# Final stage of the kernel reworked: the post-norm scale and the residual add move to the token-major side, with per-token sums of squares, separate transposes and new semaphores

A Trainium2 kernel in raw Bass, reviewed for correctness before it was run.

## The reference

~~~python
import math
import jax
import jax.numpy as jnp
from jax import lax
import numpy as np
D_MODEL = 2048
BATCH = 1
SEQ = 512
DEPTH = 2
DEC_BATCH = 8
DEC_SEQ = 1
PAST_LEN = 512
PAGE_SIZE = 128
N_META = 16
NORM_EPS = 1e-6
POOL_WIDTH = D_MODEL // 2
POOL_WINDOWS = (2, 4, 8, 16)
POOL_GROUP = POOL_WIDTH // len(POOL_WINDOWS)
POOL_CTX = max(POOL_WINDOWS) - 1
ATTN_WIDTH = D_MODEL // 2
DA_HEADS = 8
DA_VDIM = ATTN_WIDTH // DA_HEADS
DA_QKDIM = DA_VDIM // 2
DA_SCALE = DA_QKDIM ** -0.5
ROT_DIM = DA_QKDIM // 4
ROPE_THETA = 500000.0
LAMBDA_INIT = 0.8 - 0.6 * math.exp(-0.3 * 0)
Q_BLOCK = 128
EVEN_SPLITS = [POOL_WIDTH, 2 * POOL_WIDTH, 2 * POOL_WIDTH + ATTN_WIDTH,
               2 * POOL_WIDTH + 2 * ATTN_WIDTH, 2 * POOL_WIDTH + 3 * ATTN_WIDTH]
EVEN_IN = 2 * POOL_WIDTH + 4 * ATTN_WIDTH
GLA_HEADS = 4
GLA_KW = D_MODEL // 2
GLA_VW = D_MODEL
GLA_KDIM = GLA_KW // GLA_HEADS
GLA_VDIM = GLA_VW // GLA_HEADS
GLA_RANK = 16
GLA_TAU = 16.0
GLA_CHUNK = 64
ODD_SPLITS = [GLA_KW, 2 * GLA_KW, 2 * GLA_KW + GLA_VW, 2 * GLA_KW + 2 * GLA_VW]
ODD_IN = 2 * GLA_KW + 2 * GLA_VW + GLA_RANK
kernel_name = 'meta_pool_diffattn_gla_decode_step'
def rms_norm(x, g):
    xf = x.astype(jnp.float32)
    y = xf * lax.rsqrt(jnp.mean(xf * xf, axis=-1, keepdims=True) + NORM_EPS)
    return (y * g.astype(jnp.float32)).astype(x.dtype)
def partial_rope(x, positions):
    half = ROT_DIM // 2
    inv = jnp.power(ROPE_THETA, -jnp.arange(half, dtype=jnp.float32) * 2.0 / ROT_DIM)
    ang = positions.astype(jnp.float32)[:, None] * inv[None, :]
    cos = jnp.cos(ang)[None, :, None, None, :]
    sin = jnp.sin(ang)[None, :, None, None, :]
    xf = x.astype(jnp.float32)
    x1 = xf[..., :half]
    x2 = xf[..., half:ROT_DIM]
    out = jnp.concatenate([x1 * cos - x2 * sin, x2 * cos + x1 * sin, xf[..., ROT_DIM:]], axis=-1)
    return out.astype(x.dtype)
def multiscale_pool(u, prev, positions):
    T = u.shape[1]
    ext = jnp.concatenate([prev.astype(u.dtype), u], axis=1)
    cs = jnp.cumsum(ext.astype(jnp.float32), axis=1)
    cs = jnp.pad(cs, ((0, 0), (1, 0), (0, 0)))
    means = []
    for gi, w in enumerate(POOL_WINDOWS):
        c0, c1 = gi * POOL_GROUP, (gi + 1) * POOL_GROUP
        hi = cs[:, POOL_CTX + 1:POOL_CTX + 1 + T, c0:c1]
        lo = cs[:, POOL_CTX + 1 - w:POOL_CTX + 1 - w + T, c0:c1]
        cnt = jnp.minimum(w, positions + 1).astype(jnp.float32)
        means.append((hi - lo) / cnt[None, :, None])
    mean = jnp.concatenate(means, axis=-1)
    return (mean - u.astype(jnp.float32)).astype(u.dtype), ext[:, -POOL_CTX:]
def diff_attn_prompt(q, k, v, lam):
    B, L = q.shape[0], q.shape[1]
    n_blk = -(-L // Q_BLOCK)
    pad = n_blk * Q_BLOCK - L
    qb = jnp.pad(q, ((0, 0), (0, pad), (0, 0), (0, 0), (0, 0)))
    qb = qb.reshape(B, n_blk, Q_BLOCK, DA_HEADS, 2, DA_QKDIM).transpose(1, 0, 2, 3, 4, 5)
    starts = jnp.arange(n_blk, dtype=jnp.int32) * Q_BLOCK
    key_pos = jnp.arange(L, dtype=jnp.int32)
    def block(args):
        q_blk, start = args
        q_pos = start + jnp.arange(Q_BLOCK, dtype=jnp.int32)
        s = jnp.einsum('bqhmd,bkhmd->bhmqk', q_blk, k).astype(jnp.float32) * DA_SCALE
        s = jnp.where(key_pos[None, :] <= q_pos[:, None], s, -jnp.inf)
        p = jax.nn.softmax(s, axis=-1)
        pd = p[:, :, 0] - lam * p[:, :, 1]
        return jnp.einsum('bhqk,bkhe->bqhe', pd.astype(v.dtype), v)
    o = lax.map(block, (qb, starts))
    return o.transpose(1, 0, 2, 3, 4).reshape(B, n_blk * Q_BLOCK, DA_HEADS, DA_VDIM)[:, :L]
def diff_attn_sample(q, k, v, k_past, v_past, lam):
    S = q.shape[1]
    P = k_past.shape[1]
    s_past = jnp.einsum('bqhmd,bkhmd->bhmqk', q, k_past).astype(jnp.float32)
    s_new = jnp.einsum('bqhmd,bkhmd->bhmqk', q, k).astype(jnp.float32)
    s_new = jnp.where(jnp.tril(jnp.ones((S, S), dtype=bool)), s_new, -jnp.inf)
    p = jax.nn.softmax(jnp.concatenate([s_past, s_new], axis=-1) * DA_SCALE, axis=-1)
    pd = (p[:, :, 0] - lam * p[:, :, 1]).astype(v.dtype)
    return (jnp.einsum('bhqk,bkhe->bqhe', pd[..., :P], v_past)
            + jnp.einsum('bhqk,bkhe->bqhe', pd[..., P:], v))
def even_layer(h, positions, pool_prev, kv_past, pre_g, post_g, w_in, pool_w, pool_scale,
               lq1, lk1, lq2, lk2, subln_g, w_out):
    B, T, _ = h.shape
    z = rms_norm(h, pre_g) @ w_in
    u, pool_gate, q, k, v, attn_gate = jnp.split(z, EVEN_SPLITS, axis=-1)
    d, pool_state = multiscale_pool(u, pool_prev, positions)
    pool_out = jnp.einsum('btgc,gcd->btgd', d.reshape(B, T, len(POOL_WINDOWS), POOL_GROUP), pool_w)
    pool_out = pool_out.reshape(B, T, POOL_WIDTH) * pool_scale
    q = partial_rope(q.reshape(B, T, DA_HEADS, 2, DA_QKDIM), positions)
    k = partial_rope(k.reshape(B, T, DA_HEADS, 2, DA_QKDIM), positions)
    v = v.reshape(B, T, DA_HEADS, DA_VDIM)
    lam = (jnp.exp(jnp.sum(lq1.astype(jnp.float32) * lk1.astype(jnp.float32)))
           - jnp.exp(jnp.sum(lq2.astype(jnp.float32) * lk2.astype(jnp.float32))) + LAMBDA_INIT)
    if kv_past is None:
        o = diff_attn_prompt(q, k, v, lam)
    else:
        o = diff_attn_sample(q, k, v, kv_past[0], kv_past[1], lam)
    o = rms_norm(o, subln_g) * (1.0 - LAMBDA_INIT)
    mix = jnp.concatenate([pool_out * jax.nn.silu(pool_gate),
                           o.reshape(B, T, ATTN_WIDTH) * jax.nn.silu(attn_gate)], axis=-1)
    h = h + rms_norm(mix @ w_out, post_g)
    return h, k.reshape(B, T, DA_HEADS, 2 * DA_QKDIM), v, pool_state
def gla_scan(q, k, v, g, s0, chunk):
    B, T = q.shape[0], q.shape[1]
    n = T // chunk
    def to_chunks(a):
        return a.reshape(B, n, chunk, GLA_HEADS, a.shape[-1]).transpose(1, 0, 3, 2, 4)
    causal = jnp.tril(jnp.ones((chunk, chunk), dtype=bool))[:, :, None]
    def step(state, xs):
        qc, kc, vc, gc = xs
        b = jnp.cumsum(gc, axis=2)
        o_inter = jnp.einsum('bhtd,bhde->bhte', qc * jnp.exp(b), state)
        decay = jnp.exp(jnp.where(causal, b[:, :, :, None, :] - b[:, :, None, :, :], -jnp.inf))
        scores = jnp.einsum('bhtsd,bhsd->bhts', qc[:, :, :, None, :] * decay, kc)
        o = o_inter + jnp.einsum('bhts,bhse->bhte', scores, vc)
        b_last = b[:, :, -1:, :]
        state = (jnp.exp(b_last[:, :, 0, :])[..., None] * state
                 + jnp.einsum('bhsd,bhse->bhde', kc * jnp.exp(b_last - b), vc))
        return state, o
    state, o = lax.scan(step, s0.astype(jnp.float32),
                        (to_chunks(q), to_chunks(k), to_chunks(v), to_chunks(g)))
    o = o.transpose(1, 0, 3, 2, 4).reshape(B, T, GLA_HEADS, GLA_VDIM)
    return o, state
def odd_layer(h, s0, has_meta, pre_g, post_g, w_in, wa2, ba, norm_g, w_out):
    B, T, _ = h.shape
    z = rms_norm(h, pre_g) @ w_in
    q, k, v, gate, lr = jnp.split(z, ODD_SPLITS, axis=-1)
    q = q.reshape(B, T, GLA_HEADS, GLA_KDIM) * (GLA_KDIM ** -0.5)
    k = k.reshape(B, T, GLA_HEADS, GLA_KDIM)
    v = v.reshape(B, T, GLA_HEADS, GLA_VDIM)
    g = jax.nn.log_sigmoid((lr @ wa2 + ba).astype(jnp.float32)) / GLA_TAU
    g = g.reshape(B, T, GLA_HEADS, GLA_KDIM)
    if has_meta:
        o_m, st = gla_scan(q[:, :N_META], k[:, :N_META], v[:, :N_META], g[:, :N_META], s0, N_META)
        o_r, st = gla_scan(q[:, N_META:], k[:, N_META:], v[:, N_META:], g[:, N_META:], st, GLA_CHUNK)
        o = jnp.concatenate([o_m, o_r], axis=1)
    else:
        o, st = gla_scan(q, k, v, g, s0, T)
    o = rms_norm(o.astype(h.dtype), norm_g).reshape(B, T, GLA_VW) * jax.nn.silu(gate)
    h = h + rms_norm(o @ w_out, post_g)
    return h, st
def setup_inputs(seed: int = 0) -> dict:
    key = jax.random.key(seed)
    ks = jax.random.split(key, 32)
    f32 = jnp.float32
    n_pages = PAST_LEN // PAGE_SIZE
    n_used = DEC_BATCH * n_pages
    n_phys = n_used + max(1, n_used // 4)
    nrm = lambda i, shape, s: jax.random.normal(ks[i], shape, f32) * s
    gain = lambda i, n: 1.0 + 0.02 * jax.random.normal(ks[i], (n,), f32)
    page_table = jax.random.permutation(ks[6], n_phys)[:n_used].reshape(DEC_BATCH, n_pages).astype(jnp.int32)
    return {
        'x_prompt': nrm(0, (BATCH, SEQ, D_MODEL), 1.0),
        'x_sample': nrm(1, (DEC_BATCH, DEC_SEQ, D_MODEL), 1.0),
        'cache_k': nrm(2, (n_phys, PAGE_SIZE, DA_HEADS, 2 * DA_QKDIM), 1.0),
        'cache_v': nrm(3, (n_phys, PAGE_SIZE, DA_HEADS, DA_VDIM), 1.0),
        'state_pool': nrm(4, (DEC_BATCH, POOL_CTX, POOL_WIDTH), 1.0),
        'state_gla': nrm(5, (DEC_BATCH, GLA_HEADS, GLA_KDIM, GLA_VDIM), 1.0),
        'page_table': page_table,
        'meta_tokens': nrm(7, (N_META, D_MODEL), 1.0),
        'pre_norm_0': gain(8, D_MODEL),
        'post_norm_0': gain(9, D_MODEL),
        'w_in_0': nrm(10, (D_MODEL, EVEN_IN), D_MODEL ** -0.5),
        'pool_w_0': nrm(11, (len(POOL_WINDOWS), POOL_GROUP, POOL_GROUP), POOL_GROUP ** -0.5),
        'pool_scale_0': gain(12, POOL_WIDTH),
        'lambda_q1_0': nrm(13, (DA_QKDIM,), 0.1),
        'lambda_k1_0': nrm(14, (DA_QKDIM,), 0.1),
        'lambda_q2_0': nrm(15, (DA_QKDIM,), 0.1),
        'lambda_k2_0': nrm(16, (DA_QKDIM,), 0.1),
        'subln_0': gain(17, DA_VDIM),
        'w_out_0': nrm(18, (POOL_WIDTH + ATTN_WIDTH, D_MODEL), (POOL_WIDTH + ATTN_WIDTH) ** -0.5),
        'pre_norm_1': gain(19, D_MODEL),
        'post_norm_1': gain(20, D_MODEL),
        'w_in_1': nrm(21, (D_MODEL, ODD_IN), D_MODEL ** -0.5),
        'gla_wa2_1': nrm(22, (GLA_RANK, GLA_KW), GLA_RANK ** -0.5),
        'gla_ba_1': nrm(23, (GLA_KW,), 0.01),
        'gla_norm_1': gain(24, GLA_VDIM),
        'w_out_1': nrm(25, (GLA_VW, D_MODEL), GLA_VW ** -0.5),
    }
def reference(x_prompt, x_sample, cache_k, cache_v, state_pool, state_gla, page_table, meta_tokens,
              pre_norm_0, post_norm_0, w_in_0, pool_w_0, pool_scale_0, lambda_q1_0, lambda_k1_0,
              lambda_q2_0, lambda_k2_0, subln_0, w_out_0,
              pre_norm_1, post_norm_1, w_in_1, gla_wa2_1, gla_ba_1, gla_norm_1, w_out_1):
    B = x_prompt.shape[0]
    Bd, S = x_sample.shape[0], x_sample.shape[1]
    meta = jnp.broadcast_to(meta_tokens[None].astype(x_prompt.dtype), (B, N_META, D_MODEL))
    h_p = jnp.concatenate([meta, x_prompt], axis=1)
    L = h_p.shape[1]
    pos_p = jnp.arange(L, dtype=jnp.int32)
    pos_s = PAST_LEN + jnp.arange(S, dtype=jnp.int32)
    n_pages = page_table.shape[1]
    k_past = cache_k[page_table].reshape(Bd, n_pages * PAGE_SIZE, DA_HEADS, 2, DA_QKDIM)
    v_past = cache_v[page_table].reshape(Bd, n_pages * PAGE_SIZE, DA_HEADS, DA_VDIM)
    h_s = x_sample
    for layer in range(DEPTH):
        if layer % 2 == 0:
            pool_zero = jnp.zeros((B, POOL_CTX, POOL_WIDTH), h_p.dtype)
            h_p, k_new_p, v_new_p, pool_new_p = even_layer(
                h_p, pos_p, pool_zero, None, pre_norm_0, post_norm_0, w_in_0, pool_w_0, pool_scale_0,
                lambda_q1_0, lambda_k1_0, lambda_q2_0, lambda_k2_0, subln_0, w_out_0)
            h_s, k_new_s, v_new_s, pool_new_s = even_layer(
                h_s, pos_s, state_pool, (k_past, v_past), pre_norm_0, post_norm_0, w_in_0, pool_w_0,
                pool_scale_0, lambda_q1_0, lambda_k1_0, lambda_q2_0, lambda_k2_0, subln_0, w_out_0)
        else:
            s_zero = jnp.zeros((B, GLA_HEADS, GLA_KDIM, GLA_VDIM), jnp.float32)
            h_p, gla_new_p = odd_layer(h_p, s_zero, True, pre_norm_1, post_norm_1, w_in_1,
                                       gla_wa2_1, gla_ba_1, gla_norm_1, w_out_1)
            h_s, gla_new_s = odd_layer(h_s, state_gla, False, pre_norm_1, post_norm_1, w_in_1,
                                       gla_wa2_1, gla_ba_1, gla_norm_1, w_out_1)
    gla_new_p = gla_new_p.astype(state_gla.dtype)
    gla_new_s = gla_new_s.astype(state_gla.dtype)
    return (h_p[:, N_META:], h_s, k_new_p, v_new_p, pool_new_p, gla_new_p,
            k_new_s, v_new_s, pool_new_s, gla_new_s)
_drawn_inputs = setup_inputs
def setup_inputs(seed=0):
    import zlib
    import numpy as np
    out = dict(_drawn_inputs(seed))
    spreads = {}
    factors = {'post_norm_0': 2.733,
     'pool_scale_0': 3.887,
     'subln_0': 4.21,
     'post_norm_1': 4.969,
     'gla_ba_1': 8.0,
     'gla_norm_1': 5.005}
    for name, (base, spread) in spreads.items():
        noise = np.random.default_rng([zlib.crc32(name.encode()), seed]).standard_normal(out[name].shape)
        drawn = base * np.exp(spread * noise) if base else spread * noise
        out[name] = jnp.asarray(drawn.astype(out[name].dtype))
    for name, factor in factors.items():
        out[name] = (out[name] * factor).astype(out[name].dtype)
    return out
~~~

## The kernel before

This version passed the check below.

Parts that the change does not touch are left out, as marked.

~~~python
from contextlib import ExitStack
import numpy as np
import concourse.bass as bass
from concourse import mybir
F32 = mybir.dt.float32
F32R = mybir.dt.float32r
I32 = mybir.dt.int32
ALU = mybir.AluOpType
ACT = mybir.ActivationFunctionType
AX = mybir.AxisListType
P = 128
D = 2048
KT = D // P
HC = KT // 2
META, SEQ, NB = 16, 512, 8
TP = META + SEQ
T = TP + NB
TH = T // 2
TT = 4
TAIL = TP - TT * P
TB = T - TT * P
EPS = 1e-6
NH, PAIRS = 8, 4
PAGE, NPG = 128, 4
SCALE = 64 ** -0.5
LAM_INIT = 0.2
CTX = 15
GH, GK, GV, RANK, TAU = 4, 256, 512, 16, 16.0
SUB = 32
PRE0, POST0, PRE1, POST1, PSC, BA, GN, SUBG, SUBG8 = 0, 16, 32, 48, 64, 72, 80, 84, 85
C_U, C_PG, C_Q, C_K, C_V, C_AG = (1024 * i for i in range(6))
G_Q, G_K, G_V, G_G, G_LR = 0, 1024, 2048, 4096, 6144
KOFF = [0, 32, 96, 192]
KLEN = 320
PHYS = 40
RESULT_DVE = [16, 18]
RESULT_ACT = [i for i in range(20) if i not in RESULT_DVE]
TILE_ORDER = [0, 4, 1, 2, 3]
SS_COLS = [(0, TP // 2), (TP // 2, TP), (TP, T)]
class Signal:
    def __init__(self, sem, phases, by=1):
        self.sem, self.by, self.start, self.names, start = sem, by, {}, {}, 0
        for phase, names, times in phases:
            self.start[phase], self.names[phase] = start, list(names)
            start += len(names) * times
    def at(self, phase, name, i=0):
        names = self.names[phase]
        return self.sem, (i * len(names) + (self.start[phase] + names.index(name) + 1)) * self.by
    def before(self, phase, name, i=0):
        names = self.names[phase]
        return self.sem, (i * len(names) + (self.start[phase] + names.index(name))) * self.by
KB = 4
KEY_FETCH = {12: [0, 1], 13: [2, 3], 16: [4], 17: [5, 6], 18: [7]}
QUERY_FETCH = {14: [0, 1, 2, 3], 16: [4], 17: [5, 6], 18: [7]}
VALUE_FETCH = {19: [0, 1], 20: [2, 3], 23: [4, 5, 6, 7]}
KEY_SUM = {11: [0], 12: [1], 13: [2, 3], 14: [4, 5], 15: [6, 7]}
PAIR_TILES = ["qA", "kA", "qB", "kB", "vA", "gA", "vB", "gB", "u0", "u1", "p0", "p1"]
PAIR_PLAN = {
# ... lines 59 to 65 left out
HEAD_LINKS = 14
PAIR_LINKS_ACT, HEAD_LINKS_ACT = 8, 12
HEAD_TILES = ["v0", "v1", "v2", "v3", "q0", "q1", "k0", "k1", "g0", "g1", "g2", "g3"]
HEAD_PLAN = {
# ... lines 70 to 74 left out
PAIR_OPS = [x for s in range(24) for x in PAIR_PLAN.get(s, "").split()]
HEAD_OPS = [x for s in range(24) for x in HEAD_PLAN.get(s, "").split()]
PAIR_JOBS = [x for x in PAIR_OPS if x not in [f"S{t}{h}" for t in range(5) for h in "AB"]]
HEAD_JOBS = [x for x in HEAD_OPS if x[0] != "B"]
JOBS = {"pair": PAIR_JOBS, "head": HEAD_JOBS}
BY_ACT = {"pair": [j for j in PAIR_JOBS if j[:2] in ("KT", "VT", "SS", "UT", "SN")],
          "head": [j for j in HEAD_JOBS if j[:2] in ("VT", "OC", "SS")]}
BY_DVE = {p: [j for j in JOBS[p] if j not in BY_ACT[p]] for p in JOBS}
ATTN = [f"{t}A" for t in range(5)] + ["0B", "1B", "s"] + [f"{t}B" for t in range(2, 5)]
SCORES = [x for x in ATTN if x != "s"]
N_OUT0 = len(PAIR_TILES) * PAIRS
N_LR = N_OUT0 + KT
N_HEAD = N_LR + 1
N_OUT1 = N_HEAD + len(HEAD_TILES) * GH
X_SPLIT = {"in0": 0, "out0": KT, "in1": 2 * KT, "out1": 3 * KT}
X_ORDER = {"in0": list(range(KT)), "out0": [0, 1, 2, 3, 4, 5, 8, 9, 10, 11, 12, 13, 6, 14, 15, 7],
# ... lines 91 to 124 left out
def build(nc, A, O, n_both, n_first, n_second):
    y_prompt, y_sample, k_prompt, v_prompt, pool_prompt, gla_prompt, k_sample, v_sample, pool_sample, gla_sample = O
    ctx = ExitStack()
    with ctx:
        def sb(name, shape, dt=F32, where=ctx):
            return where.enter_context(nc.sbuf_tensor(name, shape, dt))
        def sem(name):
            return ctx.enter_context(nc.semaphore(name))
        h_dram = nc.dram_tensor("h_residual", [2, KT, P, T], F32, kind="Internal").ap()
        q_dram = nc.dram_tensor("q_sample_rows", [PAIRS, NB, 2 * P], F32, kind="Internal").ap()
        sn_dram = nc.dram_tensor("new_key_scores", [PAIRS, NB, 4], F32, kind="Internal").ap()
        vs_dram = nc.dram_tensor("v_sample_rows", [GH, NB, GV], F32, kind="Internal").ap()
# ... lines 137 to 152 left out
        proj = [ctx.enter_context(nc.psum_tensor(f"proj{i}", [P, 2, 512], F32)) for i in range(2)]
        score = ctx.enter_context(nc.psum_tensor("score", [P, 1024], F32))
        scratch = [ctx.enter_context(nc.psum_tensor(f"scratch{i}", [P, 512], F32)) for i in range(2)]
        banks = [proj[0][:, 0, :], proj[0][:, 1, :], proj[1][:, 0, :], proj[1][:, 1, :],
                 score[:, 0:512], score[:, 512:1024], scratch[0][:], scratch[1][:]]
        s_const, s_rows = sem("s_const"), sem("s_rows")
        s_tok, s_diag = sem("s_tok"), sem("s_diag")
        s_xin = [sem(f"s_xin{i}") for i in range(5)]
        s_xt = sem("s_xt")
        s_xd, s_xa = sem("s_xd"), sem("s_xa")
        s_raw = [sem("s_raw0"), sem("s_raw1")]
        s_hi, s_lo = sem("s_hi"), sem("s_lo")
        s_tile = sem("s_tile")
        s_evac = sem("s_evac")
        s_xhi, s_x = sem("s_xhi"), sem("s_x")
        s_sq, s_acc = sem("s_sq"), sem("s_acc")
        s_ss, s_rstd = sem("s_ss"), sem("s_rstd")
        s_hst, s_hld = sem("s_hst"), sem("s_hld")
        s_yt, s_hn = sem("s_yt"), sem("s_hn")
        s_yout = [sem("s_yout"), sem("s_yout_first")]
        s_fT, s_fd2, s_fa2 = sem("s_fT"), sem("s_fd2"), sem("s_fa2")
        s_lam, s_v = sem("s_lam"), sem("s_v")
        s_a, s_vc = sem("s_a"), sem("s_vc")
        s_full = sem("s_full")
        s_fd, s_fa = sem("s_fd"), sem("s_fa")
        s_store = sem("s_store")
        full = Signal(s_full, [("pair", PAIR_JOBS, PAIRS), ("head", HEAD_JOBS, GH)])
        free_d = Signal(s_fd, [("credit", "ab", 1), ("pair", BY_DVE["pair"], PAIRS), ("head", BY_DVE["head"], GH)])
        free_a = Signal(s_fa, [("credit", "ab", 1), ("pair", BY_ACT["pair"], PAIRS), ("head", BY_ACT["head"], GH)])
        def freed(phase, job, i):
            return (free_a if job in BY_ACT[phase] else free_d).at(phase, job, i)
        def freed_back(phase, job, i):
            sig = free_a if job in BY_ACT[phase] else free_d
            names = sig.names[phase]
            return sig.sem, i * len(names) + (sig.start[phase] + names.index(job) + 1 - len(names))
        def bank_of(phase, job):
            return scratch[JOBS[phase].index(job) % 2]
        class Chain:
            def __init__(self, sem, eng):
# ... lines 192 to 321 left out
        w_in0, w_out0, w_in1, w_out1 = A["w_in_0"], A["w_out_0"], A["w_in_1"], A["w_out_1"]
        eps, one = stat[:, 0:1], stat[:, 1:2]
        score2 = score[:].rearrange("p (b n) -> p b n", b=2)
        sq_of = [tzf, tef]
        def tile_at(buf, i, a=0, b=T):
            return buf[:, bass.ds(i, 1), a:b].rearrange("p o t -> p (o t)")
        def wchunk(w, col, kc, width=P):
            return w[kc * HC * P:(kc + 1) * HC * P, bass.ds(col, width)].rearrange("(k p) n -> p k n", p=P)
        def pair_col(i, g):
            base = {"q": C_Q, "k": C_K, "v": C_V, "g": C_AG, "u": C_U, "p": C_PG}[PAIR_TILES[i][0]]
            return (g + 1) * 256 + (base + P * (PAIR_TILES[i][1] in "B1") - 256)
        def head_col(i, s):
            kind, j = HEAD_TILES[i][0], int(HEAD_TILES[i][1])
            base, step = {"q": (G_Q, GK), "k": (G_K, GK), "v": (G_V, GV), "g": (G_G, GV)}[kind]
            return (s + 1) * step + (base + P * j - step)
        def y_buffer(i):
            i %= 15
            return wraw[:, i // 2, 4 * (i % 2):4 * (i % 2) + 4, :] if i < 4 else ybuf[:, i - 4]
        def residual_added(k):
            return s_hn, KT + k + 1
        def result_read(i):
            return (s_fd2, RESULT_DVE.index(i) + 1) if i in RESULT_DVE else (s_fa2, RESULT_ACT.index(i) + 1)
        block = ctx.enter_context(nc.Block())
        @block.sync
        def _(sp):
            def load(n, kc, w, col, width=P):
                src = wchunk(w, col, kc, width)
                sp.wait_ge(s_lo, 2 * n + kc + 1)
                sp.dma_start(wraw[:, kc, :, 0:width], src).then_inc(s_raw[kc], 16)
            xp, xs, mt = A["x_prompt"][0], A["x_sample"].rearrange("b s d -> (b s) d"), A["meta_tokens"]
            sp.dma_start(both[:], A["both"]).then_inc(s_const, 16)
            sp.dma_start(xin[0][0:META, :], mt).then_inc(s_xin[0], 16)
            sp.dma_start(xin[0][META:P, :], xp[0:P - META, :]).then_inc(s_xin[0], 16)
            sp.dma_start(xin[4][0:TAIL, :], xp[SEQ - TAIL:SEQ, :]).then_inc(s_xin[4], 16)
            sp.dma_start(xin[4][TAIL:TB, :], xs).then_inc(s_xin[4], 16)
            for name, r, n in (("pre_norm_0", PRE0, 16), ("post_norm_0", POST0, 16), ("pre_norm_1", PRE1, 16),
                               ("post_norm_1", POST1, 16), ("pool_scale_0", PSC, 8), ("gla_ba_1", BA, 8),
                               ("gla_norm_1", GN, 4), ("subln_0", SUBG, 1)):
                sp.dma_start(rows[r:r + n, :], A[name].rearrange("(k p) -> k p", p=P)).then_inc(s_rows, 16)
            for tt in range(1, TT):
                sp.dma_start(xin[tt][:], xp[tt * P - META:(tt + 1) * P - META, :]).then_inc(s_xin[tt], 16)
            load(0, 0, w_in0, pair_col(0, 0))
            load(0, 1, w_in0, pair_col(0, 0))
# ... lines 365 to 375 left out
            def pair(g, skip=0):
# ... lines 377 to 386 left out
                for c in range(skip, 24):
# ... lines 388 to 406 left out
                    if skip and c == 5:
                        sp.dma_start(h_dram[0].rearrange("k p t -> p k t"), mix[:]).then_inc(s_hst, 16)
                    if c == 13:
                        dst = sn_dram[bass.ds(g, 1)].rearrange("o b c -> (o b) c")
                        sp.wait_ge(s_snr, g + 2)
                        sp.dma_start(dst, small2[TAIL:TB, 0:4]).then_inc(s_sns, 16)
                    if c == 14:
                        src = sn_dram[bass.ds(g, 1)].rearrange("o b (c e) -> (o b c) e", e=1)
# ... lines 415 to 425 left out
            for kc in range(2):
                load(N_LR, kc, w_in1, G_LR, RANK)
            def head(s):
                for c in range(24):
                    load(N_HEAD + c // 2 + 12 * s, c % 2, w_in1, head_col(c // 2, s))
                    if c == 2:
                        sp.wait_ge(s_hn, KT)
                        src = A["gla_wa2_1"][:, bass.ds((s + 1) * GK - GK, GK)]
                        sp.wait_ge(*freed_back("head", "G11", s))
                        sp.dma_start(wa2[:], src).then_inc(s_wa2, 16)
            with sp.Fori(0, GH) as s:
                head(s)
            with sp.Fori(0, KT // 2) as i:
                out_proj(N_OUT1, w_out1, i)
            yp, ys = y_prompt[0], y_sample.rearrange("b s d -> (b s) d")
            for i in range(20):
                kq, tt, buf = i // 5, i % 5, y_buffer(i)
                f = slice(kq * 512, (kq + 1) * 512)
                sp.wait_ge(*result_read(i))
                cut = lambda a, b: buf[a:b].rearrange("p k e -> p (k e)")
                if tt == 0:
                    sp.dma_start(yp[0:P - META, f], cut(META, P)).then_inc(s_yout[i < 5], 16)
                elif tt < TT:
                    sp.dma_start(yp[tt * P - META:(tt + 1) * P - META, f], cut(0, P)).then_inc(s_yout[i < 5], 16)
                else:
                    sp.dma_start(yp[SEQ - TAIL:SEQ, f], cut(0, TAIL)).then_inc(s_yout[i < 5], 16)
                    sp.dma_start(ys[:, f], cut(TAIL, TB)).then_inc(s_yout[i < 5], 16)
            sp.wait_ge(s_yout[0], 16 * 18)
            sp.wait_ge(s_yout[1], 16 * 6)
            sp.wait_ge(s_store, 16)
            sp.wait_ge(s_hst, 16 + 16 * KT)
        @block.gpsimd
        def _(pool):
            def lo(c, slot, width=P):
                kc = slot % 2
                pool.wait_ge(s_hi, c + 1)
                pool.tensor_tensor(wlo[:, slot, :, 0:width], wraw[:, kc, :, 0:width],
                                   whi[:, slot, :, 0:width].bitcast(F32), ALU.subtract).then_inc(s_lo, 1)
            def accumulate(r, j, k):
                pool.wait_ge(s_sq, (r - 1) * KT + k + 1)
                if isinstance(k, int) and k == 0:
                    pool.tensor_copy(acc[:], sq_of[j]).then_inc(s_acc, 1)
                else:
                    pool.wait_ge(s_acc, (r - 1) * KT + k)
                    pool.tensor_tensor(acc[:], acc[:], sq_of[j], ALU.add).then_inc(s_acc, 1)
            pool.sem_inc(s_lo, 2)
            lo(0, 0)
# ... lines 473 to 476 left out
            with pool.Fori(0, PAIRS) as g:
                pair(g)
            def out_proj(r, n0, i, par, last=False, narrow=False):
                n, slot = n0 + 2 * i + par, (2 * (n0 + par) + 2) % 4
                if not last:
# ... lines 482 to 494 left out
            with pool.Fori(0, GH) as s:
                for c in range(24):
                    lo(24 * s + 2 * N_HEAD + c + 2, (2 * N_HEAD + c + 2) % 4)
                    if c == 22:
                        pool.wait_ge(s_gsq, 2 * s + 1)
                        for x, y in ((gq[:, 0, 0:TP], gq[:, 1, 0:TP]), (gk[:, 0, 0:TP], gk[:, 1, 0:TP])):
                            pool.tensor_tensor(x, x, y, ALU.add).then_inc(s_gadd, 1)
                        pool.wait_ge(s_gadd, 3 * s + 2)
                        pool.tensor_tensor(gq[:, 0, 0:TP], gq[:, 0, 0:TP], gk[:, 0, 0:TP], ALU.add).then_inc(s_gadd, 1)
            for par in range(2):
                out_proj(3, N_OUT1, 0, par)
# ... lines 506 to 511 left out
        def _(act):
# ... lines 513 to 517 left out
            def square(r, j, k, src, ready=None):
                if not (isinstance(k, int) and r == 1 and k < 2):
                    act.wait_ge(s_acc, (r - 1) * KT + k - 1)
                act.activation(sq_of[j] if src.shape[1] == T else (tz, te)[j][:], src, ACT.Square).then_inc(s_sq, 1)
            def finish_rms(r):
                act.wait_ge(s_ss, r + 1)
                chain.link(act.activation(rstd[:], score2[:, :, 0:TH], ACT.Ln, scale=1.0 / D, bias=eps))
                act.activation(rstd[:], rstd[:], ACT.Exp, scale=-0.5).then_inc(s_rstd, 1)
            act.preload_act_table_set("natural_log_exp_and_others")
            act.wait_ge(s_init, 1)
# ... lines 528 to 532 left out
            for i in range(1, 20, 2):
                tt, kq = TILE_ORDER[i // 4], i % 4
                w = P if tt < TT else TB
                if kq == 1:
                    act.wait_ge(s_xin[tt], 32 if tt in (0, 4) else 16)
                    act.activation(squares[tt][0:w], xin[tt][0:w, :], ACT.Square, accum_out=stat[0:w, 2 + tt:3 + tt]).then_inc(s_tok, 1)
                act.wait_ge(s_xt, i + 1)
                act.copy(mix[:, 4 * kq:4 * kq + 4, tt * P:tt * P + w],
                         banks[i % 8].rearrange("p (k t) -> p k t", k=4)[:, :, 0:w]).then_inc(s_xa, 1)
                if i == 17:
                    act.wait_ge(s_tok, 5)
                    chain.link(act.activation(stat[:, 2:7], stat[:, 2:7], ACT.Ln, scale=1.0 / D, bias=eps))
                    act.activation(stat[:, 8:13], stat[:, 2:7], ACT.Exp, scale=-0.5).then_inc(s_tok, 1)
            split(0, 0, 0)
            act.wait_ge(s_xd, 10)
            act.wait_ge(s_xa, 10)
            act.wait_ge(s_cols, 1)
            for k in range(KT):
                act.activation(xhi[:, k, :], mix[:, k, :], ACT.Copy, scale=cols[:, PRE0 + k:PRE0 + k + 1]).then_inc(s_xhi, 1)
                if k == HC - 1:
                    split(0, 1, 0)
            act.wait_ge(s_lam, 1)
            act.activation(lam[:, 6:8], lam[:, 4:6], ACT.Exp).then_inc(s_lam, 1)
            def sigmoid(phase, name, n, i):
                act.wait_ge(s_evac, n + 3)
                chain.link(act.activation(te[:], tz[:], ACT.Exp, scale=-1.0))
                chain.link(act.activation(te[:], te[:], ACT.Ln, bias=one))
                act.activation(te[:], te[:], ACT.Exp, scale=-1.0).then_inc(sigmoid_ready.sem, 1)
            def x_hi(stage, a, b):
                for i in range(a, b):
# ... lines 563 to 710 left out
            act.wait_ge(s_hst, 16 + 16 * KT)
            def head(s, last_head=False):
                n0 = N_HEAD + 12 * s
                def decay_logs(j):
# ... lines 715 to 718 left out
                    chain.link(act.activation(tef, tef, ACT.Exp, scale=-1.0))
                    act.activation(tef, tef, ACT.Ln, bias=one).then_inc(s_ga, 1)
                def decays(c):
                    c0, w = c * P, P if c < TT else TAIL
# ... lines 723 to 731 left out
                def decay_start(c):
                    c0, w = c * P, P if c < TT else TAIL
                    act.activation(ed[:, :, 0:w], gb[:, :, c0:c0 + w], ACT.Exp, scale=1.0 / TAU).then_inc(ed_exp.sem, 1)
                def o_rows(c):
                    c0, w = c * P, P if c < TT else TAIL
                    act.wait_ge(*full.at("head", f"OC{c}", s))
                    act.copy(og[:, :, c0:c0 + w], bank_of("head", f"OC{c}")[:, 0:4 * w].rearrange("p (v t) -> p v t", v=4)).then_inc(s_fa, 1)
                def v_rows(j):
                    act.wait_ge(*full.at("head", f"VT0{j}", s))
                    act.copy(gv[:, 0:TT, j * P:(j + 1) * P], bank_of("head", f"VT0{j}")[:].rearrange("p (t e) -> p t e", t=TT)).then_inc(s_fa, 1)
                    act.wait_ge(*full.at("head", f"VT1{j}", s))
                    act.copy(gv[0:TB, TT, j * P:(j + 1) * P], bank_of("head", f"VT1{j}")[0:TB, 0:P]).then_inc(s_fa, 1)
                def fetch_s(b):
                    i = b % 2
# ... lines 746 to 759 left out
                for c in range(24):
# ... lines 761 to 764 left out
                    if c == 4:
                        act.wait_ge(s_refs, s + 1)
                        act.activation(elast[:], lastr[:], ACT.Exp)
                        act.activation(eg[:], gb[:, :, TP:T], ACT.Exp, scale=1.0 / TAU).then_inc(s_last, 1)
                    if c in (2, 4, 6, 8): v_rows((c - 2) // 2)
                    if c == 9:
                        act.wait_ge(*free_a.at("head", "VT13", s))
                        act.dma_start(vs_dram[bass.ds(s, 1)].rearrange("o b v -> (o b) v"), gv[TAIL:TB, TT, :]).then_inc(s_vs, 16)
                        decays(0)
                    if c == 10:
# ... lines 775 to 811 left out
                    x_hi("out1", 5, 7)
                r = ek[:].rearrange("p j t -> p (j t)")[:, 0:T]
                for a, (lo_t, hi_t) in enumerate(SS_COLS):
                    act.wait_ge(*full.at("head", f"SS{a}", s))
                    act.activation(r[:, lo_t:hi_t], bank_of("head", f"SS{a}")[:, 0:hi_t - lo_t], ACT.Ln, scale=1.0 / GV, bias=eps).then_inc(s_fa, 1)
                act.wait_ge(*free_a.at("head", "SS2", s))
                act.activation(r, r, ACT.Exp, scale=-0.5).then_inc(ro_ready.sem, 1)
            with act.Fori(0, GH - 1) as s:
                chain.enter(s, HEAD_LINKS_ACT)
                head(s)
                chain.leave(GH - 1)
            head(GH - 1, last_head=True)
            x_hi("out1", 7, KT)
            act.wait_ge(s_gout, 16 * GH + 1)
            act.wait_ge(s_sout[0], 64 * GH + 1)
            act.wait_ge(s_sout[1], 64 * GH + 1)
            fetch_h(1)
            out_stage(3, N_OUT1, False)
            finish_rms(3)
            for i in RESULT_ACT:
                w = P if i % 5 < TT else TB
                act.wait_ge(s_fT, i + 1)
                if i >= 15:
                    act.wait_ge(s_yout[1], 16 * 6)
                act.copy(y_buffer(i)[0:w], banks[i % 8].rearrange("p (k e) -> p k e", k=4)[0:w]).then_inc(s_fa2, 1)
        @block.tensor
        def _(pe):
            def matmul(out, lhsT, rhs, start=True, stop=True):
                return pe.matmul(out, lhsT, rhs, start=start, stop=stop, skip_group_check=True)
            def transpose(out, x):
                return pe.transpose(out, x, ident[0:x.shape[0], 0:x.shape[0]])
            def chunk(n, par, kc):
                if kc == 0:
                    pe.wait_ge(s_evac, n + 1)
                pe.wait_ge(s_lo, 2 * n + kc + 3)
                slot = 2 * par + kc
                for a in range(2):
                    for k in range(HC):
                        x = slice(a * TH, (a + 1) * TH)
                        kt = kc * HC + k
                        out = proj[par][:, a, 0:TH]
                        matmul(out, wlo[:, slot, k, :], xhi[:, kt, x], start=kt == 0, stop=False)
                        matmul(out, whi[:, slot, k, :], xlo[:, kt, x], start=False, stop=False)
# ... lines 855 to 857 left out
            def first_tile(n, par, stage):
                pe.wait_ge(s_evac, n + 1)
                for i, kt in enumerate(X_ORDER[stage]):
                    kc, k = kt // HC, kt % HC
# ... lines 862 to 871 left out
                last.then_inc(s_tile, 1)
            def sum_squares(r):
                pe.wait_ge(s_acc, KT * r - 1)
                for a in range(2):
                    matmul(score2[:, a, 0:TH], ones, acc[:, a * TH:(a + 1) * TH], stop=False)
                pe.wait_ge(s_sq, KT * r)
                for a in range(2):
                    last = matmul(score2[:, a, 0:TH], ones, te[:, a, :], start=False)
                last.then_inc(s_ss, 1)
                pe.wait_ge(s_ss, r + 1)
                pe.sem_inc(s_acc, 1)
            pe.wait_ge(s_const, 16)
            for i in range(20):
                tt, kq = TILE_ORDER[i // 4], i % 4
                w = P if tt < TT else TB
                if kq == 0:
                    pe.wait_ge(s_xin[tt], 32 if tt in (0, 4) else 16)
                if i == 7:
                    pe.wait_ge(s_rows, 16 * 8)
                    transpose(banks[7][:, 0:85], rows[:, :]).then_inc(s_v, 1)
                    pe.wait_ge(s_cols, 1)
                if i >= 8:
# ... lines 894 to 900 left out
            for a in range(2):
                last = matmul(score2[:, a, 0:TH], ones, tz[:, a, :])
            last.then_inc(s_ss, 1)
            def pair(g):
                n0 = 12 * g
# ... lines 906 to 915 left out
                def run(op):
# ... lines 917 to 939 left out
                    if kind in ("RQ", "RK"):
                        a = int(op[2])
                        pe.wait_ge(s_c0, 96)
                        pe.wait_ge(s_evac, n0 + 2 * hb + (kind == "RK") + 3)
                        done(matmul(out[:, 0:TH], rot, tz[:, a, :]))
                    elif kind == "KT":
# ... lines 946 to 953 left out
                    elif kind == "VT":
                        pe.wait_ge(s_evac, n0 + 4 + 2 * hb + 3)
                        if op[2] == "0":
                            for t in range(TT):
# ... lines 958 to 1054 left out
            pe.wait_ge(s_rstd, 2)
            pe.wait_ge(s_evac, N_HEAD + 1)
            pe.wait_ge(*free_a.before("head", BY_ACT["head"][0], 0))
            pe.wait_ge(*free_d.before("head", BY_DVE["head"][0], 0))
            pe.wait_ge(s_lo, 2 * N_LR + 4)
            for k in range(KT):
                pe.wait_ge(s_sq, KT + k + 1)
                for a in range(2):
                    last = matmul(score2[:, a, 0:TH], ones, (tz, te)[k % 2][:, a, :], start=k == 0, stop=k == KT - 1)
                last.then_inc(s_acc, 1)
                pe.wait_ge(s_x, X_SPLIT["in1"] + k + 1)
                w = (k // HC, k % HC)
# ... lines 1067 to 1080 left out
            last.then_inc(s_tile, 1)
            pe.wait_ge(s_acc, 2 * KT)
            pe.sem_inc(s_ss, 1)
            def head(s):
# ... lines 1085 to 1095 left out
                def run(op):
# ... lines 1097 to 1113 left out
                    elif kind == "VT":
                        j = int(op[3])
                        pe.wait_ge(s_evac, n0 + j + 3)
                        if op[2] == "0":
                            for t in range(TT):
# ... lines 1119 to 1155 left out
                        for v in range(4):
                            last = matmul(out[:, v * NB:(v + 1) * NB], srow[:, v * P:(v + 1) * P], fold)
                        done(last)
                    elif kind == "SS":
                        lo_t, hi_t = SS_COLS[int(op[2])]
                        if op == "SS2":
                            pe.wait_ge(s_gadd2, 2 * s + 2)
                        else:
                            pe.wait_ge(s_gadd, 3 * s + 3)
                        done(matmul(out[:, 0:hi_t - lo_t], ones, gq[:, 0, lo_t:hi_t]))
                    else:
                        raise ValueError(op)
                for c in range(2 if s == 0 else 0, 24):
                    chunk(n0 + c // 2, (1 + c // 2) % 2, c % 2)
                    for op in (HEAD_PLAN.get(1, "") + " " if s == 0 and c == 2 else "").split() + HEAD_PLAN.get(c, "").split():
                        run(op)
            for s in range(GH):
                head(s)
            out_proj(N_OUT1, "out1")
            sum_squares(3)
            for i in range(20):
                kq, tt = i // 5, i % 5
                w = P if tt < TT else TB
                if tt == 0:
                    for k in range(4 * kq, 4 * kq + 4):
                        pe.wait_ge(*residual_added(k))
                if i == 0:
                    pe.wait_ge(s_rstd, 4)
                if i >= 8:
                    pe.wait_ge(*result_read(i - 8))
                for k in range(4):
                    last = transpose(banks[i % 8][0:w, k * P:(k + 1) * P], mix[:, 4 * kq + k, tt * P:tt * P + w])
                last.then_inc(s_fT, 1)
        @block.vector
        def _(dve):
            chain = Chain(s_vc, dve)
            link = chain.link
            def evac(n, par, dst, scale=None):
                dve.wait_ge(s_tile, n + 3)
                src = proj[par][:, :, 0:TH]
                if scale is None:
                    dve.tensor_tensor(dst, src, rstd[:], ALU.mult).then_inc(s_evac, 1)
                else:
                    dve.scalar_tensor_tensor(out=dst, in0=src, scalar=scale, in1=rstd[:], op0=ALU.mult, op1=ALU.mult).then_inc(s_evac, 1)
                dve.wait_ge(s_evac, n + 3)
            def x_lo(stage, a, b, scale_col=None):
                for i in range(a, b):
                    k = X_ORDER[stage][i]
                    dve.wait_ge(s_xhi, X_SPLIT[stage] + i + 1)
                    if scale_col is None:
                        dve.tensor_tensor(xlo[:, k, :], mix[:, k, :], xhi[:, k, :].bitcast(F32), ALU.subtract).then_inc(s_x, 1)
                    else:
                        dve.scalar_tensor_tensor(out=xlo[:, k, :], in0=mix[:, k, :], scalar=cols[:, scale_col + k:scale_col + k + 1],
# ... lines 1209 to 1214 left out
            for i in range(0, 20, 2):
# ... lines 1216 to 1218 left out
                dve.tensor_copy(mix[:, 4 * kq:4 * kq + 4, tt * P:tt * P + w],
                                banks[i % 8].rearrange("p (k t) -> p k t", k=4)[:, :, 0:w]).then_inc(s_xd, 1)
                if i == 4:
                    dve.wait_ge(s_v, 1)
# ... lines 1223 to 1229 left out
            last.then_inc(s_diag, 1)
            dve.wait_ge(s_ss, 1)
            dve.tensor_copy(rstd[:], score2[:, :, 0:TH]).then_inc(s_rstd, 1)
            x_lo("in0", 0, KT, PRE0)
            dve.wait_ge(s_c0, 96)
            dve.tensor_copy(maskr[:, 0, :], ident)
            dve.tensor_copy(maskr[:, 1, :], causal).then_inc(s_maskr, 1)
            link(dve.tensor_tensor(lam4[:, 0:3:2, :], lam4[:, 0:3:2, :], lam4[:, 1:4:2, :], ALU.mult))
            dve.tensor_reduce(lam[:, 4:6], lam4[:, 0:3:2, :], AX.X, ALU.add).then_inc(s_lam, 1)
            dve.memset(qblk[:], 0.0)
            dve.memset(pds[:], 0.0)
# ... lines 1241 to 1246 left out
            link(dve.memset(lam[:, 0:1], 1.0))
            dve.wait_ge(s_rstd, 1)
            def pair(g):
                n0 = 12 * g
# ... lines 1251 to 1278 left out
                def combine(t, hb):
                    dve.wait_ge(*exp_done.at("pair", f"{t}{'AB'[hb]}", g))
                    if t < TT:
# ... lines 1282 to 1285 left out
                        dve.scalar_tensor_tensor(out=pd[:, 0:n], in0=prob[:, 1, 0:n], scalar=small[:, 9:10], in1=prob[:, 0, 0:n],
                                                 op0=ALU.mult, op1=ALU.add).then_inc(pd_ready.sem, 1)
                    else:
                        r = 2 * TAIL
# ... lines 1290 to 1500 left out
            def head(s, last_head=False):
# ... lines 1502 to 1563 left out
                def update(c):
                    for j in range(2):
# ... lines 1566 to 1569 left out
                        else:
                            dve.scalar_tensor_tensor(out=state[:, j, :], in0=state[:, j, :], scalar=elast[:, j, c:c + 1], in1=src[:],
                                                     op0=ALU.mult, op1=ALU.add).then_inc(s_fd, 1)
                def new_state(b):
                    i = b % 2
# ... lines 1575 to 1580 left out
                for c in range(24):
# ... lines 1582 to 1625 left out
                    if c == 23:
                        dve.wait_ge(s_so, 8 * s + 8)
                        dve.tensor_copy(srow, score[:, 0:GV]).then_inc(s_srow, 1)
                        if last_head:
                            x_lo("out1", 0, 2)
# ... lines 1631 to 1635 left out
                dve.wait_ge(s_gsq, 2 * s + 2)
                dve.tensor_tensor(gq[:, :, TP:T], gq[:, :, TP:T], gk[:, :, TP:T], ALU.add).then_inc(s_gadd2, 1)
                dve.wait_ge(s_gadd2, 2 * s + 1)
                dve.tensor_tensor(gq[:, 0, TP:T], gq[:, 0, TP:T], gq[:, 1, TP:T], ALU.add).then_inc(s_gadd2, 1)
                gate(3)
                if last_head:
# ... lines 1642 to 1644 left out
                for v in range(4):
                    link(dve.scalar_tensor_tensor(out=og[:, v, :], in0=og[:, v, :], scalar=cols[:, GN + v:GN + v + 1], in1=r, op0=ALU.mult, op1=ALU.mult))
                    m = tile_at(mix, 4 * s + v)
                    last = dve.tensor_tensor(m, m, og[:, v, :], ALU.mult)
                    if v < 3:
                        link(last)
                        if last_head:
                            dve.sem_inc(s_mix, 1)
                            x_lo("out1", 7 + v, 8 + v)
                last.then_inc(s_head, 1)
                dve.wait_ge(s_head, s + 1)
            with dve.Fori(0, GH - 1) as s:
                chain.enter(s, HEAD_LINKS)
                head(s)
                chain.leave(GH - 1)
            head(GH - 1, last_head=True)
            dve.sem_inc(s_mix, 1)
            x_lo("out1", 10, KT)
            out_stage(3, N_OUT1, POST1)
            dve.wait_ge(s_rstd, 4)
            for k in range(KT + 1):
                if k < KT:
                    scaled(1, k)
                if k >= 1:
                    add_residual(1, k - 1)
            for i in RESULT_DVE:
                w = P if i % 5 < TT else TB
                dve.wait_ge(s_fT, i + 1)
                if i >= 15:
                    dve.wait_ge(s_yout[1], 16 * 6)
                dve.tensor_copy(y_buffer(i)[0:w], banks[i % 8].rearrange("p (k e) -> p k e", k=4)[0:w]).then_inc(s_fd2, 1)
_INS = ["x_prompt", "x_sample", "cache_k", "cache_v", "state_pool", "state_gla", "page_table", "meta_tokens",
        "pre_norm_0", "post_norm_0", "w_in_0", "pool_w_0", "pool_scale_0", "lambda_q1_0", "lambda_k1_0",
        "lambda_q2_0", "lambda_k2_0", "subln_0", "w_out_0", "pre_norm_1", "post_norm_1", "w_in_1",
        "gla_wa2_1", "gla_ba_1", "gla_norm_1", "w_out_1"]
_OUTS = [(1, SEQ, D), (NB, 1, D), (1, TP, NH, P), (1, TP, NH, P), (1, CTX, 1024), (1, GH, GK, GV),
         (NB, 1, NH, P), (NB, 1, NH, P), (NB, CTX, 1024), (NB, GH, GK, GV)]
def kernel(**inputs):
    import numpy as _np
    import concourse.bacc as _bacc
    from concourse.bass_utils import run_bass_kernel_spmd as _run
    nc = _bacc.Bacc("TRN2", target_bir_lowering=False, num_devices=1, dynamic_dma_scratch_size=1024)
    arrays, aps = {}, {}
    tables = constants()
    for name, a in [(n, inputs[n]) for n in _INS] + list(zip(("both", "first", "lower"), tables)):
        a = _np.ascontiguousarray(a)
        arrays[f"in_{name}"] = a
        aps[name] = nc.dram_tensor(f"in_{name}", a.shape, mybir.dt.from_np(a.dtype), kind="ExternalInput").ap()
    outs = [nc.dram_tensor(f"out_{i}", s, F32, kind="ExternalOutput").ap() for i, s in enumerate(_OUTS)]
# ... lines 1694 to 1697 left out
~~~

## The change

The last RMS norm and residual add used to run on each channel tile before it was transposed. Now TensorE transposes the residual `hbuf` and the projection output `mix` separately. ScalarE copies the turned residual into the result buffer, and one VectorE `scalar_tensor_tensor` per tile computes `mix * rstd + h` with a per-token scalar. The sums of squares are taken token-major into five columns of `score`, so the reciprocal root is a small [128, 5] operation and the residual transposes can start before the norm is ready.

~~~diff
--- before.py
+++ after.py
@@ -32,10 +32,8 @@
 G_Q, G_K, G_V, G_G, G_LR = 0, 1024, 2048, 4096, 6144
 KOFF = [0, 32, 96, 192]
 KLEN = 320
 PHYS = 40
-RESULT_DVE = [16, 18]
-RESULT_ACT = [i for i in range(20) if i not in RESULT_DVE]
 TILE_ORDER = [0, 4, 1, 2, 3]
 SS_COLS = [(0, TP // 2), (TP // 2, TP), (TP, T)]
 class Signal:
     def __init__(self, sem, phases, by=1):
@@ -169,9 +167,9 @@
         s_ss, s_rstd = sem("s_ss"), sem("s_rstd")
         s_hst, s_hld = sem("s_hst"), sem("s_hld")
         s_yt, s_hn = sem("s_yt"), sem("s_hn")
         s_yout = [sem("s_yout"), sem("s_yout_first")]
-        s_fT, s_fd2, s_fa2 = sem("s_fT"), sem("s_fd2"), sem("s_fa2")
+        s_fH, s_hc, s_fT, s_res, s_zero = sem("s_fH"), sem("s_hc"), sem("s_fT"), sem("s_res"), sem("s_zero")
         s_lam, s_v = sem("s_lam"), sem("s_v")
         s_a, s_vc = sem("s_a"), sem("s_vc")
         s_full = sem("s_full")
         s_fd, s_fa = sem("s_fd"), sem("s_fa")
@@ -336,12 +334,12 @@
             return (s + 1) * step + (base + P * j - step)
         def y_buffer(i):
             i %= 15
             return wraw[:, i // 2, 4 * (i % 2):4 * (i % 2) + 4, :] if i < 4 else ybuf[:, i - 4]
-        def residual_added(k):
-            return s_hn, KT + k + 1
-        def result_read(i):
-            return (s_fd2, RESULT_DVE.index(i) + 1) if i in RESULT_DVE else (s_fa2, RESULT_ACT.index(i) + 1)
+        def pieces(i):
+            two = [(scratch[0][:], scratch[1][:]), (proj[1][:, 0, :], proj[1][:, 1, :]),
+                   (proj[0][:, 0, :], proj[0][:, 1, :]), (score[:, 0:512], score[:, 512:1024])]
+            return two[i % 4]
         block = ctx.enter_context(nc.Block())
         @block.sync
         def _(sp):
             def load(n, kc, w, col, width=P):
@@ -440,9 +438,9 @@
             yp, ys = y_prompt[0], y_sample.rearrange("b s d -> (b s) d")
             for i in range(20):
                 kq, tt, buf = i // 5, i % 5, y_buffer(i)
                 f = slice(kq * 512, (kq + 1) * 512)
-                sp.wait_ge(*result_read(i))
+                sp.wait_ge(s_res, i + 1)
                 cut = lambda a, b: buf[a:b].rearrange("p k e -> p (k e)")
                 if tt == 0:
                     sp.dma_start(yp[0:P - META, f], cut(META, P)).then_inc(s_yout[i < 5], 16)
                 elif tt < TT:
@@ -826,15 +824,21 @@
             act.wait_ge(s_sout[0], 64 * GH + 1)
             act.wait_ge(s_sout[1], 64 * GH + 1)
             fetch_h(1)
             out_stage(3, N_OUT1, False)
-            finish_rms(3)
-            for i in RESULT_ACT:
+            def turned_h(i):
                 w = P if i % 5 < TT else TB
-                act.wait_ge(s_fT, i + 1)
+                act.wait_ge(s_fH, i + 1)
                 if i >= 15:
                     act.wait_ge(s_yout[1], 16 * 6)
-                act.copy(y_buffer(i)[0:w], banks[i % 8].rearrange("p (k e) -> p k e", k=4)[0:w]).then_inc(s_fa2, 1)
+                act.copy(y_buffer(i)[0:w], pieces(i)[1][0:w].rearrange("p (k e) -> p k e", k=4)).then_inc(s_hc, 1)
+            for i in range(2):
+                turned_h(i)
+            act.wait_ge(s_ss, 4)
+            chain.link(act.activation(stat[:, 2:7], score[:, 0:5], ACT.Ln, scale=1.0 / D, bias=eps))
+            act.activation(stat[:, 8:13], stat[:, 2:7], ACT.Exp, scale=-0.5).then_inc(s_rstd, 1)
+            for i in range(2, 20):
+                turned_h(i)
         @block.tensor
         def _(pe):
             def matmul(out, lhsT, rhs, start=True, stop=True):
                 return pe.matmul(out, lhsT, rhs, start=start, stop=stop, skip_group_check=True)
@@ -1170,23 +1174,42 @@
                     for op in (HEAD_PLAN.get(1, "") + " " if s == 0 and c == 2 else "").split() + HEAD_PLAN.get(c, "").split():
                         run(op)
             for s in range(GH):
                 head(s)
+            pe.wait_ge(s_zero, 1)
             out_proj(N_OUT1, "out1")
-            sum_squares(3)
-            for i in range(20):
+            def token_sums(src, start):
+                for tt in range(TT + 1):
+                    w = P if tt < TT else TB
+                    last = matmul(score[0:w, tt:tt + 1], src[:, tt * P:tt * P + w], ones[:, 0:1], start=start, stop=not start)
+                return last
+            def turned(bank, i, src):
                 kq, tt = i // 5, i % 5
                 w = P if tt < TT else TB
-                if tt == 0:
-                    for k in range(4 * kq, 4 * kq + 4):
-                        pe.wait_ge(*residual_added(k))
-                if i == 0:
+                for k in range(4):
+                    last = transpose(bank[0:w, k * P:(k + 1) * P], src[:, 4 * kq + k, tt * P:tt * P + w])
+                return last
+            pe.wait_ge(s_acc, 3 * KT - 1)
+            token_sums(acc, True)
+            pe.wait_ge(s_hld, 32)
+            for i in range(2):
+                if i == 1:
+                    pe.wait_ge(s_evac, N_OUT1 + KT + 1)
+                turned(pieces(i)[1], i, hbuf).then_inc(s_fH, 1)
+            pe.wait_ge(s_sq, 3 * KT)
+            token_sums(tef, False).then_inc(s_ss, 1)
+            for i in range(20):
+                if i in (2, 15):
+                    pe.wait_ge(s_evac, N_OUT1 + KT + 2)
+                if i == 3:
                     pe.wait_ge(s_rstd, 4)
-                if i >= 8:
-                    pe.wait_ge(*result_read(i - 8))
-                for k in range(4):
-                    last = transpose(banks[i % 8][0:w, k * P:(k + 1) * P], mix[:, 4 * kq + k, tt * P:tt * P + w])
-                last.then_inc(s_fT, 1)
+                if i >= 2:
+                    if i >= 4:
+                        pe.wait_ge(s_hc, i - 3)
+                    turned(pieces(i)[1], i, hbuf).then_inc(s_fH, 1)
+                if i >= 4:
+                    pe.wait_ge(s_res, i - 3)
+                turned(pieces(i)[0], i, mix).then_inc(s_fT, 1)
         @block.vector
         def _(dve):
             chain = Chain(s_vc, dve)
             link = chain.link
@@ -1659,21 +1682,19 @@
                 chain.leave(GH - 1)
             head(GH - 1, last_head=True)
             dve.sem_inc(s_mix, 1)
             x_lo("out1", 10, KT)
+            dve.memset(score[:, 0:5], 0.0).then_inc(s_zero, 1)
             out_stage(3, N_OUT1, POST1)
             dve.wait_ge(s_rstd, 4)
-            for k in range(KT + 1):
-                if k < KT:
-                    scaled(1, k)
-                if k >= 1:
-                    add_residual(1, k - 1)
-            for i in RESULT_DVE:
-                w = P if i % 5 < TT else TB
+            for i in range(20):
+                tt = i % 5
+                w = P if tt < TT else TB
+                y, h = pieces(i)
                 dve.wait_ge(s_fT, i + 1)
-                if i >= 15:
-                    dve.wait_ge(s_yout[1], 16 * 6)
-                dve.tensor_copy(y_buffer(i)[0:w], banks[i % 8].rearrange("p (k e) -> p k e", k=4)[0:w]).then_inc(s_fd2, 1)
+                dve.wait_ge(s_hc, i + 1)
+                dve.scalar_tensor_tensor(out=y_buffer(i)[0:w], in0=y[0:w].rearrange("p (k e) -> p k e", k=4), scalar=stat[0:w, 8 + tt:9 + tt],
+                                         in1=y_buffer(i)[0:w], op0=ALU.mult, op1=ALU.add).then_inc(s_res, 1)
 _INS = ["x_prompt", "x_sample", "cache_k", "cache_v", "state_pool", "state_gla", "page_table", "meta_tokens",
         "pre_norm_0", "post_norm_0", "w_in_0", "pool_w_0", "pool_scale_0", "lambda_q1_0", "lambda_k1_0",
         "lambda_q2_0", "lambda_k2_0", "subln_0", "w_out_0", "pre_norm_1", "post_norm_1", "w_in_1",
         "gla_wa2_1", "gla_ba_1", "gla_norm_1", "w_out_1"]
~~~

## The check

The check is the build for the chip, then a run in the instruction-level simulator with its race detector on. The run must end, and the outputs must be finite and agree with the reference within bounds. The ways it can end:

A. it passes
B. a data race: two accesses to the same memory (SBUF, PSUM or DRAM) that nothing orders, a PSUM bank conflict among them
C. a semaphore race: a wait that different increments can meet, or an increment or clear that is not ordered with a wait and can change what the wait sees
D. deadlock or hang: instructions wait on each other for ever, whether the build finds the cycle, the simulator stops, or the run times out
E. NaN or inf turns up in an output or on the way
F. wrong values: finite, but they differ from the reference by more than the check allows
G. a read of memory that was never written or still holds another tile's data, or an access out of bounds
H. the build refuses the kernel: no space, an operand or instruction that the hardware rules do not allow, or a check of the builder such as low-precision accumulation
I. the chip stops the program with an error

## The review, before the run

**Sums of squares in `score[:, 0:5]` (least trusted).** `token_sums` issues one matmul per token tile, `matmul(score[0:w, tt:tt + 1], src[...], ones[:, 0:1], start=start, stop=not start)`. All five columns lie in one 2 KiB bank. The first call, `token_sums(acc, True)`, sets `start=True` on every column. The second, `token_sums(tef, False)`, is meant to add the last square tile.

The Trainium skill's PSUM page says a starting matmul clears the written-bits of the whole bank on every quadrant it writes, not only those of its own columns. Tracing the first call:
- tt = 0, 1, 2 and 3 have w = 128. Each clears the bits the earlier columns set, so after tt=3 only column 3 is marked.
- tt = 4 has w = TB = 24 and touches quadrant 0 only. It clears column 3 there and marks column 4.

In the second call, columns 0 to 2 overwrite in every quadrant, and column 3 overwrites in partitions 0-31. Only column 3 on partitions 32-127 and column 4 really accumulate.

Tokens 0-415 therefore keep only the squares of channel tile 15, 128 of 2048 channels. Their mean square is about 1/16 of the true value, so `stat[:, 8:12]` is about four times too large there. `y = mix * rstd + h` is then finite but far off, in most of `y_prompt`.

The DVE memset does not help. It writes data, not bits, and it precedes the starting matmuls. It only makes column 4, rows 24-127, safe to read. The old `sum_squares` had one group per bank, so it did not meet this. `skip_group_check=True` turns the group check off.

**Order of the memset.** DVE's earlier read, `tensor_copy(srow, score[:, 0:GV])`, follows `s_so` at 8s+8. PE waits `s_zero` before `out_proj`. DVE's `x_lo` needs nothing from that projection, so there is no cycle.

**Counts.** `s_acc` reaches 32 + 15 = 47 = 3*KT-1. `s_sq` reaches 48, `s_ss` 4 and `s_rstd` 4. The dropped `sem_inc(s_acc)` has no later waiter in the code shown.

**proj banks.** N_OUT1 = 113, so n=127 uses proj[1] and n=128 uses proj[0]. Step i=1 waits `s_evac` at N_OUT1+KT+1 (n=127 done), and i=2 waits +2 (n=128 done). Both match `pieces`. The same waits cover `mix`: k ≤ 14 is ready before i=0's `mix` transpose, and k=15 by i=2.

**score and scratch banks.** PE overwrites `score` at i=3 only after `s_rstd` 4, which follows ACT's linked `Ln` read. The scratch banks were drained before head end.

**Reuse of pieces.** From i=4, `s_hc >= i-3` and `s_res >= i-3` cover copy i-4 and add i-4. ACT and DVE read different banks of each pair.

**Result buffers.** ACT writes, DVE waits `s_hc` i+1, and SP waits `s_res` i+1. Slots 0-4 return at i ≥ 15 behind `s_yout[1]` 96, which is six DMAs. Reuse of `wraw` is safe: PE has already waited for the last `s_lo`.

**Residual.** `pe.wait_ge(s_hld, 32)` fits two single-DMA fetches, though `fetch_h` is not visible. Aliasing of `ybuf` with `hbuf` cannot be excluded, but nothing shown suggests it.

**Deadlock.** ACT needs `s_fH` 1 and 2 before `s_ss` 4. PE issues both transposes first and the second sum next, then waits `s_rstd` at i=3. This closes.

**Operands.** The VectorE op has one PSUM input and [w, 4, 128] shapes on both tensors. The scalar is [w, 1]. The gain appears to be folded in by `out_stage(3, N_OUT1, POST1)`. The memset is fp32, and the stationary width is at most 128.

**Numerics.** Rows 24-127 of column 4 give Ln(eps), which is finite and unused, so no NaN arises there.

Chances: A 6, B 4, C 1, D 2, E 1, F 82, G 2, H 2, I 0.

Forecast: F

## The result

The version gave wrong values.

~~~text
output 0 (1, 512, 2048): relative error 2.312e+00 (under 2e-2 is asked for); farthest at (0, 295, 1179): 94.45479583740234 for 18.21355438232422
output 1 (8, 1, 2048): relative error 1.126e-05 (under 2e-2 is asked for); farthest at (3, 0, 314): -5.171453475952148 for -5.171830177307129
output 2 (1, 528, 8, 128): relative error 6.094e-07 (under 2e-2 is asked for); farthest at (0, 465, 1, 1): 1.8893530368804932 for 1.8893678188323975
output 3 (1, 528, 8, 128): relative error 5.401e-07 (under 2e-2 is asked for); farthest at (0, 309, 3, 56): -2.545891046524048 for -2.5458860397338867
output 4 (1, 15, 1024): relative error 5.363e-07 (under 2e-2 is asked for); farthest at (0, 1, 407): -2.7513253688812256 for -2.7513222694396973
output 5 (1, 4, 256, 512): relative error 1.070e-05 (under 2e-2 is asked for); farthest at (0, 3, 241, 304): -16.653308868408203 for -16.653535842895508
output 6 (8, 1, 8, 128): relative error 6.052e-07 (under 2e-2 is asked for); farthest at (1, 0, 0, 73): 1.7352523803710938 for 1.7352488040924072
output 7 (8, 1, 8, 128): relative error 5.726e-07 (under 2e-2 is asked for); farthest at (0, 0, 4, 9): -2.7062599658966064 for -2.7062630653381348
output 8 (8, 15, 1024): relative error 1.513e-07 (under 2e-2 is asked for); farthest at (0, 14, 664): -3.0195581912994385 for -3.019561767578125
output 9 (8, 4, 256, 512): relative error 7.429e-06 (under 2e-2 is asked for); farthest at (3, 2, 206, 399): 9.825820922851562 for 9.826054573059082
~~~

## The repair

A later version passed the same check. Against the failing version:

~~~diff
--- before.py
+++ after.py
@@ -1174,19 +1174,19 @@
                     for op in (HEAD_PLAN.get(1, "") + " " if s == 0 and c == 2 else "").split() + HEAD_PLAN.get(c, "").split():
                         run(op)
             for s in range(GH):
                 head(s)
             pe.wait_ge(s_zero, 1)
             out_proj(N_OUT1, "out1")
             def token_sums(src, start):
                 for tt in range(TT + 1):
                     w = P if tt < TT else TB
-                    last = matmul(score[0:w, tt:tt + 1], src[:, tt * P:tt * P + w], ones[:, 0:1], start=start, stop=not start)
+                    last = matmul(score[0:w, tt:tt + 1], src[:, tt * P:tt * P + w], ones[:, 0:1], start=start and tt == 0, stop=not start)
                 return last
             def turned(bank, i, src):
                 kq, tt = i // 5, i % 5
                 w = P if tt < TT else TB
                 for k in range(4):
                     last = transpose(bank[0:w, k * P:(k + 1) * P], src[:, 4 * kq + k, tt * P:tt * P + w])
                 return last
             pe.wait_ge(s_acc, 3 * KT - 1)
             token_sums(acc, True)
~~~

## Why

The fault is in `token_sums`: `matmul(score[0:w, tt:tt + 1], src[:, tt * P:tt * P + w], ones[:, 0:1], start=start, stop=not start)`. It is called as `token_sums(acc, True)` and then `token_sums(tef, False)`. The five one-column sums share one PSUM bank, and the first call sets `start=True` on all five.

The Trainium skill's page "PSUM — Partial Sum Buffer" says that a starting matmul clears the written-bits, not the data, of its whole 2 KiB bank in each 32-partition quadrant it writes. A later matmul without the flag adds where the bit is set and overwrites where it is clear.

The first call therefore runs as follows:
- The matmuls for tt = 0 to 3 have w = 128 and reach all four quadrants. Each clears the bits that the earlier columns had set. After tt = 3 only column 3 is marked.
- The matmul for tt = 4 has w = `TB` = 24 and reaches quadrant 0 only. There it clears column 3 and marks column 4.

In the second call, columns 0 to 2 overwrite everywhere and column 3 overwrites in partitions 0-31. Only column 4, and column 3 in partitions 32-127, add as intended. For positions 0-415 the squares of fifteen channel tiles, held in `acc`, are lost. What stays is the last tile's squares, about 1/16 of the sum. `stat[:, 8:12]` then comes out about four times too large for those positions.

The tool's message fits:
- Output 1 is right at 1.126e-05. The sample tokens are rows 16 to 23 of tile 4, so they use column 4, the column that accumulates.
- The farthest element of output 0 is prompt token 295. With the 16 meta tokens it is position 311, row 55 of tile 2, whose column was overwritten.
- Outputs 2 to 9 do not depend on this stage, and all agree.
- The size fits a rough estimate from the input factors. The residual has a mean square near 1 + 2.733² ≈ 8.5 and the normed branch near 4.969² ≈ 24.7. An error of three times the branch on 400 of 512 prompt tokens gives about sqrt(9 × 24.7 × 400/512 / 33.2) ≈ 2.3, if the relative error is a ratio of norms. The tool says 2.312.

The repair changes one expression, `start=start and tt == 0`. Of the ten matmuls of the two calls, only the first now clears bits, and with w = 128 it does so in all four quadrants. Columns 1 to 4 find clear bits in the first call and overwrite, which discards old contents. No later matmul clears their bits before the second call, so `tef` is added in every column. This is the page's idiom of one starting matmul for groups that share a bank with disjoint columns. It cures the fault and silences nothing. The diff holds no other change.

The memset under `s_zero` neither caused nor prevented the fault, because VectorE writes do not touch the bits. It stays in the repaired version.

The evidence does not settle which elements of output 0 were wrong, since only the farthest is printed. It also does not show whether the group check, turned off by `skip_group_check=True`, would have reported these groups.

## On a chip

Yes. The Trainium skill's PSUM page reports this bit-clearing as measured on trn2 and says that a group whose bits another group's start has cleared gives wrong numbers with no error. The kernel itself was not run on a chip in what is shown.

## The review in hindsight

The review forecast F and named the cause. The deciding step was to play the two calls column by column and quadrant by quadrant: "after tt=3 only column 3 is marked", and tt = 4 "touches quadrant 0 only". That took the clear as an effect on the whole bank, not on the one column each matmul writes.

It also separated the columns that survive from those that do not. Column 4 "really accumulate[s]" agrees with output 1 being right, and "Tokens 0-415" covers the farthest element, at position 311. The factor of four in the scale agrees with the size of the error.

It rightly refused the memset as a remedy: "It writes data, not bits". Its closing of the semaphore counts and bank reuse is borne out, since the repaired version passed with those lines unchanged.

## What to carry to other kernels

When several accumulation groups are packed into columns of one PSUM bank and stay open together, write down the written-bits per column and quadrant after each matmul. Set the start flag only on the first matmul issued there, and make sure it covers every quadrant that the later groups use. A memset of the region does not make further start flags harmless, because VectorE writes leave the bits alone. When a change turns one sum per bank into several small ones, recheck the start flags even if each group looks right alone.
